# A change to a kernel

A Trainium2 kernel in Tile for eight cores. Each change is traced through the code before it is run; then its result is given, and at the end why.

## The inputs

From the reference program:

~~~python
D_MODEL = 2048
BATCH = 1
SEQ = 256
DEPTH = 1
CHUNK = 64
N_BRANCH = 4
W_BRANCH = 1024
NORM_EPS = 1e-6
CONV_WIDTH = 3
RWKV_HEAD = 64
RWKV_HEADS = W_BRANCH // RWKV_HEAD
DECAY_LORA = 64
AAA_LORA = 64
RWKV_LN_EPS = 64e-5
FOX_HEAD = 64
FOX_HEADS = W_BRANCH // FOX_HEAD
Q_BLOCK = 128
POOL_WINDOWS = (2, 4, 8, 16)
POOL_GROUPS = len(POOL_WINDOWS)
POOL_GROUP_W = W_BRANCH // POOL_GROUPS
SHIFT_W = 3 * W_BRANCH + DECAY_LORA + AAA_LORA
IN_SIZES = (
    4 * W_BRANCH,
    SHIFT_W, W_BRANCH,
    3 * W_BRANCH, FOX_HEADS, W_BRANCH,
    W_BRANCH, W_BRANCH,
    N_BRANCH * D_MODEL,
)
N_IN = sum(IN_SIZES)
kernel_name = 'hybrid_gated_stream_encoder'
_first_inputs = setup_float32
_narrow_inputs = setup_float32
~~~

The reference program's inputs, by name, type and shape, before any split over the cores:

~~~text
x: bfloat16 [1, 256, 2048]
norm_g: bfloat16 [1, 2048]
w_in: bfloat16 [1, 2048, 22672]
b_merge: bfloat16 [1, 4, 2048]
conv_w: bfloat16 [1, 3, 1024]
rwkv_mu: bfloat16 [1, 3200]
rwkv_w0: bfloat16 [1, 1024]
rwkv_w2: bfloat16 [1, 64, 1024]
rwkv_a0: bfloat16 [1, 1024]
rwkv_a2: bfloat16 [1, 64, 1024]
rwkv_kk: bfloat16 [1, 1024]
rwkv_ka: bfloat16 [1, 1024]
rwkv_rk: bfloat16 [1, 16, 64]
rwkv_ln_g: bfloat16 [1, 1024]
rwkv_ln_b: bfloat16 [1, 1024]
fox_bf: bfloat16 [1, 16]
pool_w: bfloat16 [1, 4, 256, 256]
pool_scale: bfloat16 [1, 1024]
w_branch: bfloat16 [1, 4, 1024, 2048]
w_out: bfloat16 [1, 2048, 2048]
final_g: bfloat16 [2048]
~~~

## The kernel

This version passes the check below. Parts that the changes do not touch are left out, as marked.

~~~python
import math
import numpy as np
import ml_dtypes
import concourse.bass as bass
import concourse.tile as tile
from concourse import mybir
from concourse.libnrt import PhysicalAddress, get_dma_mask_from_physical, logical_to_physical_core_id
BF = mybir.dt.bfloat16
F32 = mybir.dt.float32
U16 = mybir.dt.uint16
I32 = mybir.dt.int32
ACT = mybir.ActivationFunctionType
OP = mybir.AluOpType
GROUPS = [list(range(8))]
KAPPA = 0.5 * math.exp(-0.5)
C8 = ("core_a", "core_b", "hbm")
def input_shard_spec():
    return {
        "conv_w": (None, None, C8),
        "rwkv_w0": (None, C8),
        "rwkv_w2": (None, None, C8),
        "rwkv_a0": (None, C8),
# ... lines 23 to 59 left out
    def add(name, m):
        off[name] = sum(c.shape[1] for c in cols)
        cols.append(np.asarray(m, np.float32))
# ... lines 63 to 84 left out
def _pool_mats():
    t = np.arange(256)
    out = np.zeros((8, 256, 256))
    for core in range(8):
        w = (2, 4, 8, 16)[core // 2]
        s_, t_ = t[:, None], t[None, :]
        cnt = np.minimum(t_ + 1, w)
        out[core] = np.where((s_ <= t_) & (s_ > t_ - w), 1.0 / cnt, 0.0) - (s_ == t_)
    return out.astype(ml_dtypes.bfloat16)
def kernel(tc, ins, outs):
    nc = tc.nc
    V, S, P, T, SP = nc.vector, nc.scalar, nc.gpsimd, nc.tensor, nc.sync
# ... lines 97 to 100 left out
    NCON = cnp.shape[1]
# ... lines 102 to 106 left out
    with ExitStack() as es:
        one = es.enter_context(tc.tile_pool(name="one", bufs=1))
        work = es.enter_context(tc.tile_pool(name="work", bufs=2))
        wp = es.enter_context(tc.tile_pool(name="wp", bufs=4))
        psm = es.enter_context(tc.tile_pool(name="psm", bufs=2, space=bass.MemoryType.PSUM))
        pss = es.enter_context(tc.tile_pool(name="pss", bufs=3, space=bass.MemoryType.PSUM))
        def mm_tile():
            return psm.tile([128, 512], F32, name="mm", tag="mm")
        def sm_tile(tag="sm"):
            return pss.tile([128, 512], F32, name="sm", tag=tag)
        def tp_tile(tag="sm"):
            return pss.tile([128, 1024], BF, name="tp", tag=tag)
        def big(name, dt=F32, w=256, pool=one, tag=None):
            return pool.tile([128, w], dt, name=name, tag=tag or name)
        U = [one.tile([128, 2, 256], BF, name="U%d" % e) for e in range(6)]
        Ud = one.tile([128, 3, 256], BF, name="Ud")
        YY = {b: one.tile([128, 8, 256], BF, name="YY%d" % b) for b in range(4)}
        everyM = [one.tile([128, 2, 8, 128], BF, name="everyM%d" % i) for i in range(2)]
        everyF = [one.tile([128, 8, 260], U16, name="everyF%d" % i) for i in range(2)]
        lall = one.tile([128, 8, 32], BF, name="lall")
        wz = one.tile([128, 128], BF, name="wz")
        V.memset(wz[:], 0.0)
        rowsg = one.tile([16, 128], BF, name="rowsg")
        rows = one.tile([128, 128], BF, name="rows")
        V.memset(rows[:], 0.0)
        rows2 = one.tile([128, 128], BF, name="rows2")
# ... lines 133 to 154 left out
        def pair_wait(dst, k):
            cc.wait_inc(slots[k], 16, acquire=[dst[:]], expected_ns=2500)
        def gather(dst, src, k):
            inc = cc.remote_dma_broadcast_einops(dst, src, remote_sem=slots[k], repeat="R p f -> S p R f")
            cc.wait_inc(slots[k], inc, acquire=[dst])
        xt = one.tile([128, 2, 2048], BF, name="xt", tag="xt")
        xv = ins["x"][0].rearrange("(i p) d -> p i d", p=128)
        con = one.tile([128, NCON], BF, name="con")
# ... lines 163 to 166 left out
        SECT = ((5120, 4096), (6144, 7296), (8320, 9344), (10368, 11408), (1024, 2048), (0, 3072), (12432, 13456))
        w_e = [wp.tile([128, 16, 256], BF, name="we%d" % e, tag="w2") for e in range(4)]
        w_lc = one.tile([128, 16, 18], BF, name="w_lc")
        lw = one.tile([128, 2, 128], BF, name="lw")
        lsnd = one.tile([128, 2, 16], BF, name="lsnd")
        mu = ins["rwkv_mu"]
        def cn(name, w=128):
            return con[:, off[name]:off[name] + w]
        def row1(q, r, ap):
            q.dma_start(out=(rows2 if r > 22 and r < 27 else rows)[r:r + 1], in_=ap)
        def hold(ap, after, act=False):
            if after is not None:
                with tc.high_priority():
                    if act:
                        S.copy(ap, after)
                    else:
                        V.tensor_copy(ap, after)
        def load_e(e, k0, k1):
            s1, s2 = SECT[e]
            if e == len(w_e):
                w_e.append(wp.tile([128, 16, 256], BF, name="we%d" % e, tag="w2"))
            SP.dma_start(out=w_e[e][:, k0:k1], in_=wv[:, k0:k1, bass.ds(grp * 256 + par * (s2 - s1) + s1, 256)])
        def load_pair(name, s1, s2, after=None):
            t = wp.tile([128, 16, 256], BF, name=name, tag="w2")
            hold(t[0:1, 0, 0:2], after, True)
            SP.dma_start(out=t[:], in_=wv[:, :, bass.ds(grp * 256 + par * (s2 - s1) + s1, 256)])
            return t
        def load_x(eng, q):
            eng.dma_start(out=xt[:, :, 512 * q:512 * q + 512], in_=xv[:, :, 512 * q:512 * q + 512])
        identf = one.tile([128, 128], F32, name="identf")
        ones = big("ones")
        eps = one.tile([128, 1], F32, name="eps")
        b10 = one.tile([128, 1], F32, name="b10")
        ftk = one.tile([128, 2, 128], F32, name="ftk")
        c3 = one.tile([128, 256], BF, name="c3")
        gT = one.tile([128, 16], F32, name="gT")
        bk = one.tile([128, 2, 2, 2, 128], BF, name="bk")
        vtok = one.tile([128, 2, 384], BF, name="vtok")
        Gb = one.tile([128, 4, 256], BF, name="Gb")
        Gk = one.tile([128, 4, 256], BF, name="Gk")
        Nn = one.tile([128, 4, 128], BF, name="Nn")
        saz = one.tile([128, 2, 384], BF, name="saz")
        kT = one.tile([128, 2, 256], BF, name="kT")
        vk = one.tile([128, 2, 384], BF, name="vk")
        cum = one.tile([128, 257], F32, name="cum")
        ones2 = one.tile([128, 128], BF, name="ones2")
        hT = one.tile([128, 16, 256], BF, name="hT")
        ss = one.tile([128, 2, 4], F32, name="ss")
        sse = one.tile([128, 2], F32, name="sse")
        lnx = one.tile([128, 2], F32, name="lnx")
        rstd = one.tile([128, 2], F32, name="rstd")
        rdg = one.tile([128, 2, 128], F32, name="rdg")
        prm = one.tile([128, 48], F32, name="prm")
        prm2 = one.tile([128, 48], F32, name="prm2")
        rbc = big("rbc")
        dv = one.tile([128, 32], F32, name="dv")
        bf2 = one.tile([2, 1], BF, name="bf2")
        bff = one.tile([2, 1], F32, name="bff")
        sq = big("sq", BF)
        fc = one.tile([2, 256], F32, name="fc")
        fx = one.tile([2, 256], F32, name="fx")
        fa = one.tile([2, 256], F32, name="fa")
        lcp = one.tile([128, 2, 8, 16], BF, name="lcp")
# ... lines 230 to 233 left out
        def col(j):
            return (prm if 18 < j < 23 or 26 < j < 31 else prm2)[:, j:j + 1]
        def proj_n(ps, w, k):
            for c in range(2):
                T.matmul(ps[:, 256 * c:256 * c + 256], lhsT=w[:, k, 128 * c:128 * c + 128], rhs=hN[:, k],
                         start=(k == 0 and c == 0), stop=(k == 15 and c == 1))
        def norm(k):
            P.tensor_tensor(hN[:, k:k + 2], hT[:, k:k + 2], rbc[:].unsqueeze(1).to_broadcast([128, 2, 256]),
                            op=OP.mult)
        def proj_raw(ps, w, k0=0, k1=16):
            for k in range(k0, k1):
                for c in range(2):
                    T.matmul(ps[:, 256 * c:256 * c + 256], lhsT=w[:, k, 128 * c:128 * c + 128], rhs=hT[:, k],
                             start=(k == 0 and c == 0), stop=(k == 15 and c == 1))
        def pair_proj(e):
            ps = mm_tile()
            proj_raw(ps, w_e[e])
            return ps
        def pair_evac(e, ps):
            snd = work.tile([128, 2, 256], BF, name="snd", tag="snd")
            with tc.high_priority():
                if e < 4:
                    V.tensor_tensor(snd[:], ps[:].rearrange("p (a b) -> p a b", a=2),
                                    rbc[:].unsqueeze(1).to_broadcast([128, 2, 256]), op=OP.mult)
                else:
                    S.copy(snd[:].rearrange("p a b -> p (a b)"), ps[:])
            return snd
        def pair_out(e, ps, dst):
            snd = pair_evac(e, ps)
            pair_send(snd, dst, e, pool_branch=(e == 6))
            pair_wait(dst, e)
            return snd[0:1, 0, 0:2]
        def mixed(src, j, name):
            t = big(name)
            S.activation(t[:], src, ACT.Copy, scale=dv[:, j:j + 1])
            V.scalar_tensor_tensor(t[:, 1:256], src[:, 0:255], col(27 + j), t[:, 1:256], op0=OP.mult, op1=OP.add)
            return t
        junks = [one.tile([128, 1024], BF, name="junk%d" % n) for n in range(2)]
        def square(eng, i, c0, c1, n):
            junk = junks[eng is V]
            if eng is V:
                V.scalar_tensor_tensor(junk[:, 0:c1 - c0], xt[:, i, c0:c1], 1.0, xt[:, i, c0:c1], op0=OP.mult,
                                       op1=OP.mult, accum_out=ss[:, i, n:n + 1])
            else:
                S.activation(junk[:, 0:c1 - c0], xt[:, i, c0:c1], ACT.Square, accum_out=ss[:, i, n:n + 1])
        def turn(q):
            for k in range(4 * q, 4 * q + 4):
                pt = tp_tile(("sm", "fx")[k % 2])
                for i in range(2):
                    T.transpose(pt[:, i * 128:(i + 1) * 128], xt[:, i, k * 128:(k + 1) * 128], ident)
                if k % 2:
                    S.activation(hT[:, k], pt[:, 0:256], ACT.Copy, scale=gT[:, k:k + 1])
                else:
                    V.tensor_scalar(hT[:, k], pt[:, 0:256], gT[:, k:k + 1], None, op0=OP.mult)
        def silu2(src, name, tag=None):
            t = big(name, tag=tag)
            S.activation(t[:], src, ACT.Tanh, scale=0.5)
            V.scalar_tensor_tensor(t[:], t[:], 1.0, src, op0=OP.add, op1=OP.mult)
            return t
        with tc.manual_schedule(engines={mybir.EngineType.PE, mybir.EngineType.DVE, mybir.EngineType.Activation,
# ... lines 294 to 369 left out
            hN = one.tile([128, 16, 256], BF, name="hN", tag="xt")
# ... lines 371 to 405 left out
            w_e.append(wp.tile([128, 16, 256], BF, name="we4", tag="w2"))
# ... lines 407 to 448 left out
            def load_m():
                b = len(w_m)
                t = wp.tile([128, 16, 256], BF, name="wm%d" % b, tag="w2")
                w_m.append(t)
                return t
            def fetch_m(t):
                b = w_m.index(t)
                SP.dma_start(out=t[:], in_=wv[:, :, bass.ds(pid * 256 + (14480 + 2048 * b), 256)])
            def fetch_b(b):
                SP.dma_start(out=w_b[b], in_=ins["w_branch"][0, b].rearrange("(r p) d -> p r d", p=128))
            def pend(eng, ap, after):
                (S.copy if eng is S else V.tensor_copy)(ap, after)
            def section(e):
                ps = mm_tile()
# ... lines 463 to 516 left out
            wb2 = [one.tile([128, 2, 8, 256], BF, name="wb%d" % n) for n in range(2)]
            w_b = {b: wb2[n // 2][:, n % 2] for n, b in enumerate((0, 3, 2, 1))}
            w_o = one.tile([128, 16, 256], BF, name="w_o")
            pmat = one.tile([128, 2, 256], BF, name="pmat")
            pw = one.tile([128, 2, 128], BF, name="pw")
            xc = one.tile([128, 2, 256], BF, name="xc")
            fgb = one.tile([128, 256], BF, name="fgb")
            th = one.tile([128, 4, 2, 256], BF, name="th")
            done_sections = []
            merged = [one.tile([128, 2, 128], BF, name="mg%d" % i) for i in range(2)]
            acc = [one.tile([128, 2, 128], F32, name="acc%d" % i) for i in range(2)]
            def merge(b, i, n, t, tag):
                ts = slice(128 * i, 128 * i + 128)
                ps = sm_tile(tag)
                for r in range(8):
                    T.matmul(ps[:, 0:128], lhsT=w_b[b][:, r, 128 * t:128 * t + 128], rhs=YY[b][:, r, ts],
                             start=(r == 0), stop=(r == 7))
                    if r % 4 == 3:
                        yield
                if n == 0:
                    V.scalar_tensor_tensor(acc[i][:, t], th[:, b, t, ts], 1.0, ps[:, 0:128], op0=OP.add, op1=OP.mult)
                    return
                tmp = work.tile([128, 128], F32, name="tmp", tag="tmp")
                V.scalar_tensor_tensor(tmp[:], th[:, b, t, ts], 1.0, ps[:, 0:128], op0=OP.add, op1=OP.mult)
                if n < 3:
                    V.tensor_add(acc[i][:, t], tmp[:], acc[i][:, t])
                    return
                V.tensor_add(merged[i][:, t], tmp[:], acc[i][:, t])
                minc[i] += cc.remote_dma_broadcast_einops(everyM[i][:, t], merged[i][:, t], remote_sem=slots[11 + i],
                                                          repeat="R p f -> S p R f")
                if t:
                    cc.wait_inc(slots[11 + i], minc[i], acquire=[everyM[i][:]])
            minc = [0, 0]
            def stream():
                for e in range(3, 7):
                    yield from section(e)
                    done_sections.append(e)
                for b in range(4):
                    yield from gates(b)
                    done_sections.append(7 + b)
                for t in range(2):
                    for n, b in enumerate((0, 3, 2)):
                        yield from merge(b, 0, n, t, ("sm", "fx")[(3 * t + n) % 2])
            dense = stream()
            def fill(n):
                for _ in range(n):
                    next(dense, None)
            def diag(ap):
                return ap.rearrange("p (h c) -> p h c", h=2)[:, :, 0:64]
            def bc4(ap, n=4):
                return ap.unsqueeze(1).to_broadcast([128, n, ap.shape[-1]])
# ... lines 568 to 584 left out
            kM = one.tile([128, 4], F32, name="kM")
            V.tensor_scalar(kM[:, 0:2], cum[:, 64:257:128], KAPPA, None, op0=OP.mult)
            V.tensor_scalar(kM[:, 2:4], cum[:, 64:257:128], -KAPPA, None, op0=OP.mult)
            E1 = one.tile([128, 2, 129], F32, name="E1")
            E2 = one.tile([128, 2, 128], F32, name="E2")
# ... lines 590 to 592 left out
            sfac = one.tile([128, 1], F32, name="sfac")
# ... lines 594 to 597 left out
            ar = one.tile([128, 2, 2, 128], BF, name="ar")
# ... lines 599 to 613 left out
            def arf(j):
                return ar[:, j].rearrange("p a t -> p (a t)")
            def score(q, dst, js=(0, 1)):
                for j in js:
                    ps = sm_tile()
                    for h in range(2):
                        T.matmul(ps[:, 256 * h:256 * h + 256], lhsT=bk[:, h, j, q], rhs=arf(j), start=(h == 0),
                                 stop=(h == 1))
                    V.copy_predicated(dst[:, 2 * j:2 * j + 2], mask2, ps[:].rearrange("p (h t) -> p h t", h=2))
# ... lines 623 to 630 left out
            Nls = [one.tile([128, 4, 128], BF, name="Nl%d" % l) for l in range(1, 7)]
            def nl(l):
                (V if l == 1 else P).tensor_tensor(Nls[l - 1][:], Nn[:], bc4(cn("lev%d" % l)), op=OP.mult)
            Tt = work.tile([128, 4, 128], BF, name="Tt", tag="Tt")
# ... lines 635 to 637 left out
            Tm = work.tile([128, 4, 128], BF, name="Tm", tag="Tm")
            V.tensor_tensor(Tm[:], Nn[:], bc4(cn("lev0")), op=OP.mult)
            V.tensor_tensor(Tm[:], Tm[:], bc4(ident), op=OP.add)
            Tp = work.tile([128, 4, 4], BF, name="Tp", tag="Tp")
            Mp = work.tile([128, 4, 4], BF, name="Mp", tag="Mp")
# ... lines 643 to 647 left out
            bktok = one.tile([128, 2, 128], BF, name="bktok")
# ... lines 649 to 651 left out
            def side_rwkv():
# ... lines 653 to 659 left out
                V.scalar_tensor_tensor(xv_[:, 1:256], U[1][:, 0, 0:255], col(29), xv_[:, 1:256], op0=OP.mult, op1=OP.add)
                S.copy(vb[:], xv_[:])
                bkt = tp_tile("fx")
                for q in range(2):
                    for h in range(2):
                        T.transpose(bkt[:, (q * 2 + h) * 128:(q * 2 + h) * 128 + 128], bk[:, h, 0, q], ident)
                for q in range(2):
                    S.copy(bktok[:, q].rearrange("p (h c) -> p h c", h=2), diag(bkt[:, q * 256:q * 256 + 384]))
                yield
                P.tensor_tensor(fc[:], fc[:], c3[0:2], op=OP.subtract)
# ... lines 670 to 695 left out
            mine = [one.tile([128, 256], BF, name="mine%d" % b) for b in range(4)]
            def fox():
# ... lines 698 to 709 left out
                for h in range(2):
                    prs = []
                    for qi in range(2):
                        W = 128 * (qi + 1)
# ... lines 714 to 718 left out
                        mx = work.tile([128, 1], F32, name="mx", tag="mx")
                        V.tensor_reduce(mx[:], lp[:, 0:W], axis=mybir.AxisListType.X, op=OP.max, negate=True)
                        pr = work.tile([128, 256], BF, name="pr", tag="pr")
                        sm = work.tile([128, 1], F32, name="smx", tag="smx")
                        S.activation(pr[:, 0:W], lp[:, 0:W], ACT.Exp, bias=mx[:], accum_out=sm[:])
                        yield
                        V.reciprocal(sm[:], sm[:])
# ... lines 726 to 728 left out
                    pTp = tp_tile("fx")
                    for qi in range(2):
                        T.transpose(pTp[:, qi * 128:qi * 128 + 128], prs[qi][:, 0:128], ident)
                        if qi:
                            T.transpose(pTp[:, 256:384], prs[qi][:, 128:256], ident)
                    pT = work.tile([128, 384], BF, name="pT", tag="pT")
                    V.tensor_copy(pT[:], pTp[:, 0:384])
                    pTs.append(pT)
                yield
                op_ = sm_tile("fx")
                for h in range(2):
                    T.matmul(op_[:, 0:256], lhsT=vk[:, 0, 128 * h:128 * h + 128], rhs=pTs[h][:, 0:256], start=(h == 0),
                             stop=False)
                    T.matmul(op_[:, 128:256], lhsT=vk[:, 1, 128 * h:128 * h + 128], rhs=pTs[h][:, 256:384], start=False,
                             stop=(h == 1))
                V.scalar_tensor_tensor(mine[2][:], op_[:, 0:256], 0.5, sgc[:], op0=OP.mult, op1=OP.mult)
                gather(YY[2][:], mine[2][:], 9)
                yield
            def conv():
                s_ = one.tile([128, 258], F32, name="s_", tag="cum")
                V.memset(s_[:, 0:2], 0.0)
                P.tensor_tensor(out=s_[:, 2:258], in0=U[4][:, 0], in1=U[4][:, 1], op=OP.mult)
                z = big("z", tag="tw")
                sga = silu2(U[5][:, 1], "sga", "xl")
                yield
                V.tensor_scalar(z[:], s_[:, 2:258], col(18), None, op0=OP.mult)
                yield
                V.scalar_tensor_tensor(z[:], s_[:, 1:257], col(17), z[:], op0=OP.mult, op1=OP.add)
                yield
                V.scalar_tensor_tensor(z[:], s_[:, 0:256], col(16), z[:], op0=OP.mult, op1=OP.add)
                yield
                V.scalar_tensor_tensor(z[:], z[:], 0.5, sga[:], op0=OP.mult, op1=OP.mult)
                yield
                V.tensor_mul(mine[0][:], z[:], U[5][:, 0])
                gather(YY[0][:], mine[0][:], 7)
                yield
            def pooling():
                sgd = big("sgd", tag="tha")
                S.activation(sgd[:], Ud[:, 2], ACT.Tanh, scale=0.5)
                yield
                V.scalar_tensor_tensor(sgd[:], sgd[:], 1.0, Ud[:, 2], op0=OP.add, op1=OP.mult)
                P.tensor_scalar(sgd[:], sgd[:], 0.5, col(26), op0=OP.mult, op1=OP.mult)
                yield
                y1p = sm_tile("fx")
                for j in range(2):
                    for c_ in range(2):
                        T.matmul(y1p[:, j * 128:j * 128 + 128], lhsT=Ud[:, c_, j * 128:j * 128 + 128], rhs=pw[:, c_],
                                 start=(c_ == 0), stop=(c_ == 1))
                y1 = one.tile([128, 2, 128], BF, name="y1")
                S.copy(y1[:].rearrange("p a b -> p (a b)"), y1p[:, 0:256])
                yield
                yield
                py = sm_tile("fx")
                for j in range(2):
                    T.matmul(py[:, 0:256], lhsT=y1[:, j], rhs=pmat[:, j], start=(j == 0), stop=(j == 1))
                V.tensor_mul(mine[3][:], sgd[:], py[:, 0:256])
                gather(YY[3][:], mine[3][:], 10)
                yield
            def sides():
                yield from side_rwkv()
                yield from fox()
            def sides2():
                while not held.get("late"):
                    yield
                yield
                yield from conv()
                while 7 not in done_sections:
                    yield
                yield from pooling()
            side, side2 = sides(), sides2()
            def step(n):
                fill(n // 4)
                next(side, None)
                fill(n // 2)
                next(side2, None)
                fill(n - n // 4 - n // 2)
            def blocks(full, B):
                return full.rearrange("p c (n k) -> p c n k", k=B)
            def spread(eng, dst, small, mask, B, n):
                eng.tensor_tensor(dst, small.unsqueeze(2).to_broadcast([128, 4, n, B]), mask, op=OP.mult)
            def block_mask(B):
                m = cn("bones" if B == 64 else "bm%d" % B).rearrange("p (n k) -> p n k", k=B)
                return m.unsqueeze(1).to_broadcast([128, 4, 128 // B, B])
            def half_mask(B):
                return cn("hm%d" % B, 2).unsqueeze(1).unsqueeze(3).to_broadcast([128, 4, 2, B])
            def packed(name, B):
                return work.tile([128, 4, B], BF, name=name, tag=name)
            for l in range(1, 7):
                B = 2 << l
                held["late"] = l > 4
                ps = sm_tile()
                for c in range(4):
                    T.matmul(ps[:, c * B:c * B + B], lhsT=Nls[l - 1][:, c], rhs=Tp[:, c], start=True, stop=True)
                P1 = packed("P1", B)
                S.copy(P1[:].rearrange("p a b -> p (a b)"), ps[:, 0:4 * B])
                if l < 6:
                    P1f = work.tile([128, 4, 128], BF, name="P1f", tag="P1f")
                    spread(V, blocks(P1f[:], B), P1[:], block_mask(B), B, 128 // B)
                if l < 5:
                    nl(l + 2)
                step(4 + l // 5)
                ps2 = sm_tile()
                for c in range(4):
                    T.matmul(ps2[:, c * B:c * B + B], lhsT=Tm[:, c], rhs=P1[:, c], start=True, stop=True)
                Tn = packed("Tn", B)
                V.tensor_add(Tn[:].rearrange("p a b -> p (a b)"), ps2[:, 0:4 * B], Tp[:].rearrange("p a b -> p (a b)"))
                if l < 6:
                    ps3 = sm_tile()
                    for c in range(4):
                        T.matmul(ps3[:, c * B:c * B + B], lhsT=P1f[:, c], rhs=Mp[:, c], start=True, stop=True)
                    Mn = packed("Mn", B)
                    V.tensor_add(Mn[:].rearrange("p a b -> p (a b)"), ps3[:, 0:4 * B],
                                 Mp[:].rearrange("p a b -> p (a b)"))
                    Tp, Mp = packed("Tp", 2 * B), packed("Mp", 2 * B)
                    spread(V, blocks(Tp[:], B), Tn[:], half_mask(B), B, 2)
                    Tm = work.tile([128, 4, 128], BF, name="Tm", tag="Tm")
                    spread(P, blocks(Tm[:], B), Mn[:], block_mask(B), B, 128 // B)
                    if l < 5:
                        spread(V, blocks(Mp[:], B), Mn[:], half_mask(B), B, 2)
                step(4 + l // 5)
            Tt = Tn
            mvs = one.tile([128, 2, 2, 2], F32, name="mvs")
            bst = one.tile([128, 2, 2, 6], F32, name="bst")
            nwt = one.tile([128, 3, 4], F32, name="nwt")
            ysb = one.tile([128, 2, 128], F32, name="ysb")
            yn = one.tile([128, 2, 128], BF, name="yn")
            s1 = one.tile([128, 128], BF, name="s1")
            def moments(j):
                for h in range(2):
                    V.bn_stats(bst[:, j, h], ysb[:, j, 64 * h:64 * h + 64])
                for h in range(2):
                    V.bn_aggr(mvs[:, j, h], bst[:, j, h])
            for j in range(2):
                rp = sm_tile()
                for h in range(2):
                    c, hs = j * 2 + h, slice(64 * h, 64 * h + 64)
                    T.matmul(rp[:, hs], lhsT=Gk[:, c, 0:128], rhs=vtok[:, j, 192 * h:192 * h + 64], start=(h == 0),
                             stop=(h == 1 and j == 0))
                if j:
                    T.matmul(rp[:, 0:128], lhsT=ar[:, j, 0], rhs=s1[:], start=False, stop=True)
                rhs = work.tile([128, 128], BF, name="rhs", tag="rhs")
                V.tensor_copy(rhs[:], rp[:, 0:128])
                step(3)
                sp_ = sm_tile()
                for h in range(2):
                    T.matmul(sp_[:, 64 * h:64 * h + 64], lhsT=Tt[:, j * 2 + h], rhs=rhs[:, 64 * h:64 * h + 64],
                             start=True, stop=True)
                V.tensor_copy(diag(saz[:, j]), sp_[:, 0:128].rearrange("p (h c) -> p h c", h=2))
                step(3)
                if j:
                    moments(0)
                if j == 0:
                    st = sm_tile()
                    T.matmul(st[:, 0:128], lhsT=bktok[:, 0], rhs=diag(saz[:, 0]), start=True, stop=False)
                    T.matmul(st[:, 0:128], lhsT=bktok[:, 1], rhs=diag(vtok[:, 0]), start=False, stop=True)
                    V.scalar_tensor_tensor(s1[:], st[:, 0:128], sfac[:], cn("bones"), op0=OP.mult, op1=OP.mult)
                    step(3)
                yp = sm_tile()
                for h in range(2):
                    T.matmul(yp[:, 64 * h:64 * h + 64], lhsT=Gk[:, j * 2 + h, 128:256],
                             rhs=vtok[:, j, 192 * h:192 * h + 64], start=(h == 0), stop=False)
                if j:
                    T.matmul(yp[:, 0:128], lhsT=ar[:, j, 1], rhs=s1[:], start=False, stop=False)
                for h in range(2):
                    T.matmul(yp[:, 64 * h:64 * h + 64], lhsT=Gb[:, j * 2 + h, 128:256],
                             rhs=saz[:, j, 192 * h:192 * h + 64], start=False, stop=(h == 1))
                S.copy(ysb[:, j], yp[:, 0:128])
                step(3)
            moments(1)
            vh, y_, t_ = nwt[:, 0], nwt[:, 1], nwt[:, 2]
            V.tensor_scalar(vh, mvs[:, :, :, 1].rearrange("p j h -> p (j h)"), 64e-5, None, op0=OP.add)
            V.tensor_scalar(y_.bitcast(I32), vh.bitcast(I32), 1, None, op0=OP.logical_shift_right)
            V.tensor_scalar(y_.bitcast(I32), y_.bitcast(I32), -1, 0x5F3759DF, op0=OP.mult, op1=OP.add)
            for _ in range(2):
                V.scalar_tensor_tensor(t_, y_, -0.5, y_, op0=OP.mult, op1=OP.mult)
                V.tensor_mul(t_, t_, vh)
                V.scalar_tensor_tensor(y_, t_, 1.5, y_, op0=OP.add, op1=OP.mult)
                step(3)
            for j in range(2):
                for h in range(2):
                    (V if j else P).tensor_scalar(yn[:, j, 64 * h:64 * h + 64], ysb[:, j, 64 * h:64 * h + 64], mvs[:, j, h, 0:1],
                                    y_[:, 2 * j + h:2 * j + h + 1], op0=OP.subtract, op1=OP.mult)
            step(3)
            step(3)
            fill(4)
            ynp = tp_tile()
            for j in range(2):
                T.transpose(ynp[:, 128 * j:128 * j + 128], yn[:, j], ident)
            rv = big("rv", tag="nkk")
            V.scalar_tensor_tensor(rv[:], ynp[:, 0:256], col(24), A2[:], op0=OP.mult, op1=OP.add)
            V.scalar_tensor_tensor(mine[1][:], rv[:], 0.5, held["sgb"][:], op0=OP.mult, op1=OP.mult)
            gather(YY[1][:], mine[1][:], 8)
            for _ in range(40):
                step(4)
            fill(200)
            for q, (b, i, n, t) in enumerate(((1, 0, 3, 0), (1, 0, 3, 1), (0, 1, 0, 0), (3, 1, 1, 0), (2, 1, 2, 0),
                                              (1, 1, 3, 0), (0, 1, 0, 1), (3, 1, 1, 1), (2, 1, 2, 1), (1, 1, 3, 1))):
                for _ in merge(b, i, n, t, ("sm", "fx")[q % 2]):
                    pass
            fin = [one.tile([128, 260], U16, name="fin%d" % i) for i in range(2)]
            def root_send(i):
                for arm in tc.SwitchCoreId([mybir.EngineType.Pool], n=n_arms):
                    rank, _, (pd, mask) = plans[arm.node_id_4 & 1][arm.pa.phys]
                    pa = PhysicalAddress.from_phys(pd)
                    cc.remote_dma_fused([bass.RemoteDMATransfer(
                        dma_engine_mask=mask, srcs=[fin[i][:]],
                        dsts=[bass.Dst(everyF[i][:, rank], rid=pa.rid, pnc=pa.pnc, write_sem=slots[13 + i].sem)])])
                    if rank == 0:
                        cc.wait_inc(slots[13 + i], 64, acquire=[everyF[i][:]])
            def out_half(i):
                ps = [mm_tile() if i else sm_tile(("sm", "fx")[c]) for c in range(2)]
                for c in range(2):
                    T.matmul(ps[c][:, 0:128], lhsT=ones2[:], rhs=xc[:, i, 128 * c:128 * c + 128], start=True, stop=False)
                for t in range(2):
                    for c in range(2):
                        for r in range(8):
                            T.matmul(ps[c][:, 0:128], lhsT=everyM[i][:, t, r],
                                     rhs=w_o[:, 2 * r + t, 128 * c:128 * c + 128], start=False,
                                     stop=(r == 7 and t == 1))
                for c in range(2):
                    junk2 = work.tile([128, 128], BF, name="junk2", tag="junk2")
                    S.activation(junk2[:], ps[c][:, 0:128], ACT.Square, scale=0.5 / math.sqrt(2048.0),
                                 accum_out=fin[i][:, 2 * c:2 * c + 2].bitcast(F32))
                    V.scalar_tensor_tensor(fin[i][:, 4 + 128 * c:132 + 128 * c].bitcast(BF), ps[c][:, 0:128], 0.5,
                                           fgb[:, 128 * c:128 * c + 128], op0=OP.mult, op1=OP.mult)
                root_send(i)
            ots = one.tile([128, 2, 8, 256], BF, name="ots", tag="xt")
            def final_half(i):
                fs = work.tile([128, 1], F32, name="fs", tag="fs")
                V.tensor_reduce(fs[:], everyF[i][:, :, 0:4].bitcast(F32), axis=mybir.AxisListType.XY, op=OP.add)
                S.activation(fs[:], fs[:], ACT.Ln, bias=eps[:])
                S.activation(fs[:], fs[:], ACT.Exp, scale=-0.5)
                ot = ots[:, i]
                for q0, q1, eng, q in ((0, 2, V, SP), (5, 8, S, S), (2, 5, V, SP)):
                    src = everyF[i][:, q0:q1, 4:260].bitcast(BF)
                    if eng is V:
                        V.tensor_scalar(ot[:, q0:q1], src, fs[:], None, op0=OP.mult)
                    else:
                        S.activation(ot[:, q0:q1], src, ACT.Copy, scale=fs[:])
                    q.dma_start(out=out[0, 128 * i:128 * i + 128, 256 * q0:256 * q1],
                                in_=ot[:, q0:q1].rearrange("p r c -> p (r c)"))
            out_half(0)
            S.preload_act_table_set("natural_log_exp_and_others")
            out_half(1)
            final_half(0)
            final_half(1)
~~~

## The check

Each version is built for the chip and then run in the instruction-level simulator with its race detector on. The run must end, and the outputs must be finite and agree with the reference within bounds. A version can fail by a data race, a semaphore race, a deadlock, NaN or inf, wrong values, a read of memory that it has not written, or a refusal by the build. The simulator fills memory that was never written with NaN and refuses most reads of bytes that still belong to an earlier tile. Tile gives a tile its slot at its first write; tiles of one tag take their slots in the order in which the code first writes them, while other ready work may be reordered; a deadlock over slots is found when the kernel is built.

## Change 1, to the kernel above

~~~diff
--- before.py
+++ after.py
@@ -926,6 +926,7 @@
                 for _ in merge(b, i, n, t, ("sm", "fx")[q % 2]):
                     pass
             fin = [one.tile([128, 260], U16, name="fin%d" % i) for i in range(2)]
+            stt = [one.tile([128, 2], F32, name="stt%d" % i) for i in range(2)]
             def root_send(i):
                 for arm in tc.SwitchCoreId([mybir.EngineType.Pool], n=n_arms):
                     rank, _, (pd, mask) = plans[arm.node_id_4 & 1][arm.pa.phys]
@@ -948,7 +949,7 @@
                 for c in range(2):
                     junk2 = work.tile([128, 128], BF, name="junk2", tag="junk2")
                     S.activation(junk2[:], ps[c][:, 0:128], ACT.Square, scale=0.5 / math.sqrt(2048.0),
-                                 accum_out=fin[i][:, 2 * c:2 * c + 2].bitcast(F32))
+                                 accum_out=stt[i][:, c:c + 1])
                     V.scalar_tensor_tensor(fin[i][:, 4 + 128 * c:132 + 128 * c].bitcast(BF), ps[c][:, 0:128], 0.5,
                                            fgb[:, 128 * c:128 * c + 128], op0=OP.mult, op1=OP.mult)
                 root_send(i)
~~~

### Trace

1. Hunk 1 adds two tiles, `stt0` and `stt1`, each [128, 2] F32 in pool `one` (bufs=1), each with its own tag. Hunk 2 moves the `accum_out` of the Square activation in `out_half` from `fin[i][:, 2 * c:2 * c + 2].bitcast(F32)` to `stt[i][:, c:c + 1]`. No semaphore, PSUM tile or loop bound is altered.

2. Space. `stt` holds 8 bytes per partition per tile, so even with padding the growth is small beside a pool of multi-KiB tiles. The full total cannot be formed, because some allocations are left out. Nothing printed points to a space refusal.

3. Is the new operand legal? `stt[i][:, c:c + 1]` is [128, 1] F32 in SBUF. The old operand was two U16 columns viewed as F32, also [128, 1]. For c=0 it writes bytes 0..3 of the row and for c=1 bytes 4..7, both 4-byte aligned. ScalarE may write SBUF, so the operand stands.

4. Does the new write race with anything? For i=0 the activations c=0 and c=1 write `stt0` columns 0 and 1, and for i=1 they write `stt1`. No line reads `stt`. ps[c] is read by S and then by V exactly as before, and Tile serializes two engines' accesses to one bank. The write brings no ordering problem, but its result has no consumer.

5. Who writes `fin[i]` now? Row layout: 260 U16 elements, 520 bytes. The remaining writer is `V.scalar_tensor_tensor(fin[i][:, 4 + 128 * c:132 + 128 * c].bitcast(BF), ...)`. At c=0 it covers columns 4..131 and at c=1 columns 132..259. Together they cover 4..259, which leaves columns 0..3, that is bytes 0..7, of every partition.

6. Could another line fill columns 0..3? `fin` is created just above `root_send`, and everything from there to the end is printed. There is no memset of `fin`, and `root_send` only reads it. The removed `accum_out` was the sole writer: c=0 wrote columns 0:2 and c=1 wrote columns 2:4. Nothing replaces it.

7. Who reads those columns? `root_send(i)` uses `srcs=[fin[i][:]]`, the full 260 columns, so the remote DMA reads 8 bytes per partition that nothing wrote. This happens first for i=0, on every core, on each plan arm. The tags `fin0` and `fin1` are used once each, so no previous tile of the tag put data there, and the bytes are never-written memory that the simulator filled with NaN.

8. Does the read stop at the transfer, or are the bytes harmless afterwards? The destination is `everyF[i][:, rank]`, [128, 260] for each of eight ranks. `final_half` then runs `V.tensor_reduce(fs[:], everyF[i][:, :, 0:4].bitcast(F32), axis=mybir.AxisListType.XY, op=OP.add)`, which sums 8 × 2 = 16 F32 values per partition, all taken from the unwritten columns. `fs` feeds `Ln`, then `Exp` with scale -0.5, and then scales all eight column blocks of the output. So if the copy of U16 bytes were let through, the NaN bytes would reach this `tensor_reduce`. The bytes are used with full weight.

9. Could a memset of `everyF` in the left-out lines rescue this? On the core that receives the sends, the DMA overwrites the whole [128, 260] slice of each rank, columns 0..3 included, so any earlier value there is replaced.

10. Waits. The removed operand also carried the S-to-DMA dependency of `fin`. The V writes of columns 4..259 still order the DMA for those columns. The S activation no longer gates the send, which matters to no byte that is still written. `cc.wait_inc(slots[13 + i], 64, acquire=[everyF[i][:]])` keeps its count, since the number of transfers is unchanged; no deadlock or semaphore race follows.

11. Weighing. One fault is certain on every schedule: `fin0[:, 0:4]` is never written, while `srcs=[fin[i][:]]` reads it. It is met first at the send of half 0, as a read of unwritten memory. Its consequence, NaN at `tensor_reduce`, comes later and would be the symptom if the integer-typed transfer is not stopped. The forecast is a failure by a read of memory that was never written, with NaN as the near alternative.

Verdict before the run: it reads memory that it has not written, or goes out of bounds (chance of passing: 2 in 100).

### Result

The version read memory that it had not written, or went out of bounds.

~~~text
concourse.bass_interp.WorkerFailure: Worker process crashed during simulation: 1 (exit code 1), 2 (exit code 1), 3 (exit code 1), 8 (exit code 1)
Worker 1 raised RuntimeError: Attempt to read data for sbuf tensor fin0_3341 (id: 211) accessed memory that's partially uninitialized
(The other workers' errors are in this exception's `raised`, and on stderr.)
~~~

## Trying a fix

Steps 6 and 7 found this: `fin0_3341` is `fin0`, partially uninitialized because columns 0..3 lost their only writer, the redirected `accum_out`, before `srcs=[fin[i][:]]` reads all 260. The sums in `stt[i]` must reach `fin[i][:, 0:4]` before `root_send(i)`, for both halves.

~~~diff
--- before.py
+++ after.py
@@ -953,4 +953,5 @@
                     V.scalar_tensor_tensor(fin[i][:, 4 + 128 * c:132 + 128 * c].bitcast(BF), ps[c][:, 0:128], 0.5,
                                            fgb[:, 128 * c:128 * c + 128], op0=OP.mult, op1=OP.mult)
+                V.tensor_copy(fin[i][:, 0:4].bitcast(F32), stt[i][:])
                 root_send(i)
             ots = one.tile([128, 2, 8, 256], BF, name="ots", tag="xt")
~~~

The copy moves two F32 sums per partition into the four U16 columns, so all 260 are written before the send. Both operands are [128, 2] F32, so no value is converted. Tile orders the copy after both ScalarE accumulations and the send after the copy. Space is unchanged from the version that built, and no semaphore count moves. The remaining risk is a second fault in left-out lines, which is small. Chance of passing: 96 in 100.

The patched version passed the check.

The pass confirms that with the copy in place each send reads only written bytes and the outputs agree with the reference; it was not run on a chip. The patch cures the fault and keeps `stt` as the accumulator. The direct write into `fin[i]`, which the change gave up, is not restored: the send now waits for one more VectorE instruction per half. One line in `out_half` serves both halves, so no other place needs mending.

## Why change 1 failed

The rule that decides the case is that every byte a transfer like this send reads must have been written; it comes from the check's description. Before the change the two `accum_out` writes, four columns in all, protected the full-row send, since they and the two VectorE writes together filled the 260 columns.

A chip would be harmed too: `final_half` sums `everyF[i][:, :, 0:4].bitcast(F32)` over eight ranks, and the result scales every output column. Stale bytes would take the place of the sum of squares; this was not run.

The trace in hindsight. The forecast was right, and steps 5 to 7 decided it; they hold. The message settles the doubt left in steps 8 and 11: the integer-typed transfer is stopped at its source, before NaN can reach `Ln` or `Exp`. Step 10 is false where it says that the ScalarE activation no longer gates the send: only the direct dependency through `fin[i]` is gone. By step 4 Tile still orders the VectorE read of `ps[c]` after the activation on the same bank, and the send waits for that VectorE write; the forecast does not rest on this. Step 2 could not form the space total because of left-out lines; the simulator ran, so the build accepted the space. Step 9 allowed for an unseen memset of `everyF` and rightly found it irrelevant. The patched version passed, so no second fault was hidden behind the first.

To carry over. When an accumulator output or other side result is moved to a new buffer, list who still writes the old bytes and who reads the whole old tile, a full-tile send included; a new tile with no reader is the sign to look for.
